# A change to a kernel

A Trainium2 kernel in Tile for eight cores. Each change is traced through the code before it is run; then its result is given, and at the end why.

## The inputs

From the reference program:

~~~python
D_MODEL = 2048
BATCH = 1
SEQ = 256
DEPTH = 1
HEAD_DIM = 128
A_Q_HEADS = 8
A_KV_HEADS = 2
A_WINDOW = 128
A_BLOCK = 128
B_HEADS = 8
GRID_W = 64
B_WIN_R = 8
B_WIN_C = 16
B_QBLK_R = 8
B_QBLK_C = 16
D_FF = 5632
MACARON_W = 0.5
RMS_EPS = 1e-6
NEG_INF = -1e30
A_Q_W = A_Q_HEADS * HEAD_DIM
A_KV_W = A_KV_HEADS * HEAD_DIM
B_W = B_HEADS * HEAD_DIM
IN_PROJ_W = A_Q_W + 2 * A_KV_W + 3 * B_W + 2 * D_MODEL
kernel_name = "hybrid_window_gqa_natten2d_macaron"
_drawn_inputs = setup_float32
def setup_float32(seed: int = 0) -> dict:
    key = jax.random.key(0)
    ks = jax.random.split(key, 20)
    f32 = jnp.float32
    def w(k, shape, fan_in):
        return jax.random.normal(k, shape, f32) * (fan_in ** -0.5)
    def gain(k):
        return 1.0 + 0.05 * jax.random.normal(k, (DEPTH, D_MODEL), f32)
    return {
        "x": jax.random.normal(ks[0], (BATCH, SEQ, D_MODEL), f32),
        "ffn1_pre_g": gain(ks[1]),
        "ffn1_w_in": w(ks[2], (DEPTH, D_MODEL, 2 * D_FF), D_MODEL),
        "ffn1_w_out": w(ks[3], (DEPTH, D_FF, D_MODEL), D_FF),
        "ffn1_post_g": gain(ks[4]),
        "mix_pre_g": gain(ks[5]),
        "w_in": w(ks[6], (DEPTH, D_MODEL, IN_PROJ_W), D_MODEL),
        "b_gate": 0.01 * jax.random.normal(ks[7], (DEPTH, 2 * D_MODEL), f32),
        "sink_a": jax.random.normal(ks[8], (DEPTH, A_Q_HEADS), f32),
        "rpb_b": 0.02 * jax.random.normal(ks[9], (DEPTH, B_HEADS, 2 * B_WIN_R - 1, 2 * B_WIN_C - 1), f32),
        "w_up_a": w(ks[10], (DEPTH, A_Q_W, D_MODEL), A_Q_W),
        "w_up_b": w(ks[11], (DEPTH, B_W, D_MODEL), B_W),
        "w_out": w(ks[12], (DEPTH, D_MODEL, D_MODEL), D_MODEL),
        "mix_post_g": gain(ks[13]),
        "ffn2_pre_g": gain(ks[14]),
        "ffn2_w_in": w(ks[15], (DEPTH, D_MODEL, 2 * D_FF), D_MODEL),
        "ffn2_w_out": w(ks[16], (DEPTH, D_FF, D_MODEL), D_FF),
        "ffn2_post_g": gain(ks[17]),
    }
def setup_float32(seed=0):
    import zlib
    import numpy as np
    out = dict(_drawn_inputs(seed))
    spreads = {}
    factors = {'b_gate': 8.0, 'rpb_b': 6.602, 'ffn2_post_g': 3.582}
    for name, (base, spread) in spreads.items():
        noise = np.random.default_rng([zlib.crc32(name.encode()), seed]).standard_normal(out[name].shape)
        drawn = base * np.exp(spread * noise) if base else spread * noise
        out[name] = __import__('jax').numpy.asarray(drawn.astype(out[name].dtype))
    for name, factor in factors.items():
        out[name] = (out[name] * factor).astype(out[name].dtype)
    return out
def setup_inputs():
    return {k: jnp.asarray(v).astype(jnp.bfloat16) for k, v in setup_float32(0).items()}
~~~

## The kernel

This version passes the check below.

~~~python
import numpy as np
import ml_dtypes
import concourse.bass as bass
from concourse import mybir
BF = mybir.dt.bfloat16
F32 = mybir.dt.float32
ACT = mybir.ActivationFunctionType
ALU = mybir.AluOpType
AX = mybir.AxisListType
NCORE = 8
D = 2048
KC = 16
FSH = 704
EPS = 1e-6
NEG = -1e30
SCALE = 128 ** -0.5
SYNC = mybir.DependencyInfo(mybir.DependencyClass.Sync, mybir.DependencyReason.DATA)
def input_shard_spec():
    c8 = ("core_a", "core_b", "hbm")
    return {
        "ffn1_w_out": (None, c8, None),
        "ffn2_w_out": (None, None, c8),
        "w_out": (None, c8, None),
        "w_up_a": (None, None, c8),
        "w_up_b": (None, None, c8),
    }
def _tables():
    p = np.arange(128)
    ident = np.eye(128, dtype=np.float32)
    anti = ident[::-1].copy()
    sel = (p[:, None] % 16 == np.arange(16)[None, :]).astype(np.float32)
    ones = np.full((128, 128), 1.0 / D, np.float32)
    const = np.concatenate([ident, anti, sel, ones], axis=1)
    q = np.arange(256)
    qc = q % 64
    cs = np.clip(qc - 8, 0, 48)
    valid = (qc[None, :] >= cs[:, None]) & (qc[None, :] < cs[:, None] + 16)
    mb = np.where(valid, 0.0, NEG).astype(np.float32)
    d = np.abs(q[:, None] - q[None, :]).astype(np.float32)
    def rev(m):
        return np.stack([m[0:128][::-1], m[128:256][::-1]], axis=1)
    per = []
    for c in range(8):
        tabs = []
        for s in range(2):
            if c < 4:
                h = 2 * c + s
                tabs.append(rev(np.where(d <= 128, -(2.0 ** -(h + 1)) * d, NEG)))
            else:
                tabs.append(rev(mb))
        tab = np.stack(tabs, axis=1).reshape(128, 1024)
        oh = (p[:, None] == 16 * c + np.arange(16)[None, :]).astype(np.float32)
        fl = np.zeros((128, 4), np.float32)
        fl[:, 0] = 1.0 if c >= 4 else 0.0
        fl[:, 1] = 1.0 if c < 4 else 0.0
        fl[:, 2] = 0.0 if c < 4 else NEG
        per.append(np.concatenate([tab, oh, fl], axis=1))
    per = np.concatenate(per, axis=0)
    return const.astype(ml_dtypes.bfloat16), per.astype(ml_dtypes.bfloat16)
def kernel(tc, ins, outs):
    with tc.sbuf_pool(name="wp", bufs=1) as wp, tc.sbuf_pool(name="ap", bufs=1) as ap, \
            tc.psum_pool(name="ps", bufs=8) as pp:
        with tc.manual_schedule():
            _body(tc, ins, outs, wp, ap, pp)
def _body(tc, ins, outs, wp, ap, pp):
    nc = tc.nc
    out = outs[0]
    const_np, per_np = _tables()
    const_d = nc.inline_tensor(const_np, name="const_tab")
    per_d = nc.inline_tensor(per_np, name="core_tab")
    rpb_pad = nc.dram_tensor("rpb_pad", [14, 128], BF)
    mm = nc.tensor.matmul
    V, S = nc.vector, nc.scalar
    def bank(dt=F32):
        return pp.tile([128, 512 if dt == F32 else 1024], dt, name="bank", tag="bank")
    def st(shape, dt, name, tag=None):
        return ap.tile(shape, dt, name=name, tag=tag or name)
    x0 = st([128, 2, 512], BF, "x0")
    nc.sync.dma_start(out=x0[:], in_=ins["x"][0].rearrange("(t p) d -> p t d", p=128)[:, :, 0:512])
    pid = nc.sync.partition_id()
    gpid = nc.gpsimd.partition_id()
    xr = st([32, D], BF, "xr", "part0")
    for t in range(2):
        nc.gpsimd.dma_start(out=xr[t * 16:(t + 1) * 16, :], in_=ins["x"][0, t * 128:(t + 1) * 128, :][bass.ds(gpid * 16, 16), :])
    rs_recv = [st([128, 4, 512], BF, f"rs{h}") for h in range(2)]
    u2t = [st([128, 8, KC, 16], BF, f"u2_{h}") for h in range(2)]
    r2b = [st([128, 8, 16], F32, f"r2b_{h}") for h in range(2)]
    r3b = [st([128, 8, 16], F32, f"r3b_{h}") for h in range(2)]
    att = [st([128, 8, 256], BF, f"att{i}") for i in range(2)]
    u3 = [a[:].rearrange("p r (c t) -> p r c t", c=KC) for a in att]
    u2 = [u[:] for u in u2t]
    fins = [u[:].rearrange("p r c t -> p r (c t)") for u in u2t]
    hnat = [r[:].rearrange("p a b -> p (a b)") for r in rs_recv]
    r0s = st([128, 8, 32], F32, "r0s")
    sqr = [st([128, 8, 2], F32, f"sqr{h}") for h in range(2)]
    wqkv = wp.tile([128, 3, KC, 256], BF, name="wqkv")
    wflat = wqkv[:].rearrange("p a c f -> p (a c f)")
    hall = wflat[:, 0:10240].rearrange("p (h r k t) -> p h r k t", h=2, r=8, k=5)
    hall5 = wflat[:, 10240:11264].rearrange("p (h a t) -> p h a t", h=2, a=4)
    shared = [t[:] for t in (*rs_recv, *u2t, *r2b, *r3b, *att, *sqr, r0s, wqkv)]
    coll = tc.collective(replica_groups=[list(range(NCORE))], shared_outs=shared, sems=60)
    with coll as cc:
        sem_iter = iter(cc.sems)
        def xfer(out_ap, in_ap, **kw):
            s = next(sem_iter)
            inc = cc.remote_dma_broadcast_einops(out_ap, in_ap, remote_sem=s, **kw)
            cc.wait_inc(s, inc, acquire=[out_ap])
        wlog = []
        def wdma(out_, in_, depth=4, after=None):
            d = nc.sync.dma_start(out=out_, in_=in_)
            if len(wlog) >= depth:
                tc.add_manual_dep(d.ins, wlog[-depth].ins.name, SYNC, reason="depth")
            if after is not None:
                tc.add_manual_dep(d.ins, after.ins.name, SYNC, reason="after")
            wlog.append(d)
        def win_loader(w):
            v = ins[w][0].rearrange("(c p) (two f) -> p c two f", p=128, two=2)
            tiles = []
            def load(c, **kw):
                t = wp.tile([128, 2 * FSH], BF, name=f"win{c}", tag=f"win{c}")
                tiles.append(t)
                wdma(t[:].rearrange("p (a f) -> p a f", a=2), v[:, c, :, bass.ds(pid * FSH, FSH)], **kw)
            return tiles, load
        wo5 = wp.tile([128, D], BF, name="wo5")
        wo = [wp.tile([128, 5, 512], BF, name=f"wo{j}") for j in range(4)]
        w1, load1 = win_loader("ffn1_w_in")
        for c in range(KC):
            load1(c, depth=3 if c < 8 else 4)
        w = ins["ffn1_w_out"]
        wdma(wo5[64:128, :], w[0, 0:64, :])
        for j in range(4):
            wdma(wo[j][:], w[0, 64:704, j * 512:(j + 1) * 512].rearrange("(k p) f -> p k f", p=128))
        wm = ins["w_in"][0].rearrange("(c p) f -> p c f", p=128)
        b4 = pid // 4
        rel = b4 * (pid % 4)
        wg = wp.tile([128, 2, KC, 256], BF, name="wg")
        wup = wp.tile([128, 2, 8, 256], BF, name="wup")
        wout = wp.tile([128, 2, D], BF, name="wout")
        def col_loads(tile, i, off):
            return [(tile[:, i, hh * 4:(hh + 1) * 4, :], wm[:, hh * 4:(hh + 1) * 4, bass.ds(off, 256)]) for hh in range(4)]
        l_qkv, l_g, l_u = [], [], []
        for i, off in enumerate([pid * 256 + b4 * 512, b4 * 1536 + rel * 256 + 1024, b4 * 2304 + rel * 256 + 1280]):
            l_qkv.append(col_loads(wqkv, i, off))
        l_qkv = [l[hh] for hh in range(4) for l in l_qkv]
        for i, off in enumerate([4608, 6656]):
            l_g += col_loads(wg, i, pid * 256 + off)
        for i, n in enumerate(["w_up_a", "w_up_b"]):
            for hh in range(2):
                l_u.append((wup[:, i, hh * 4:(hh + 1) * 4, :], ins[n][0].rearrange("(h p) f -> p h f", p=128)[:, hh * 4:(hh + 1) * 4, :]))
        for i in range(2):
            for hh in range(2):
                l_u.append((wout[:, i, hh * 1024:(hh + 1) * 1024], ins["w_out"][0, i * 128:(i + 1) * 128, hh * 1024:(hh + 1) * 1024]))
        def issue(loads, n, after=None, depth=4):
            for i in range(n):
                wdma(*loads.pop(0), after=after if i == 0 else None, depth=depth)
        issue(l_qkv, 5)
        w2, load2 = win_loader("ffn2_w_in")
        cst = st([128, 400], BF, "cst")
        S.dma_start(out=cst[:, 0:128], in_=const_d[:, 0:128])
        ident, anti, sel, onesd = cst[:, 0:128], cst[:, 128:256], cst[:, 256:272], cst[:, 272:400]
        g0 = st([16, 128], BF, "g0")
        S.dma_start(out=g0[:], in_=ins["ffn1_pre_g"][0, :].rearrange("(c p) -> c p", p=128))
        S.dma_start(out=cst[:, 128:400], in_=const_d[:, 128:400])
        per = st([128, 20], BF, "per")
        tab = st([128, 1024], BF, "tab")
        onehot = per[:, 0:16]
        wtile = st([128, 512], BF, "wtile", "P0")
        V.memset(wtile[:], 0.0)
        onesf = st([128, 128], F32, "onesf")
        V.memset(onesf[:], 1.0)
        epst = st([128, 1], F32, "epst")
        V.memset(epst[:], EPS)
        meanf = st([128, 1], F32, "meanf")
        nc.gpsimd.memset(meanf[:], 1.0 / D)
        mhalf = st([128, 2], F32, "mhalf")
        V.memset(mhalf[:], -0.5)
        dum = st([128, 1], F32, "dum")
        V.memset(dum[:], 1.0)
        def table(func):
            S.activation(dum[:], dum[:], func)
        gpb = st([128, 256], BF, "gpb")
        rpb = st([128, 2, 6, 64], BF, "rpb")
        biasb = st([128, 2, 2, 256], BF, "biasb")
        l_b = [(tab[:], per_d[bass.ds(pid * 128, 128), 0:1024])]
        for s in range(2):
            for a in range(2):
                l_b.append((rpb[a * 64:(a + 1) * 64, s, :, :], bass.AP(rpb_pad, (7 * s + a) * 128, [[1, 64], [128, 6], [1, 64]])))
        l_b.append((gpb[:], ins["ffn2_post_g"][0, bass.ds(pid * 256, 256)].partition_broadcast(128)))
        wb = bank()
        for n in [512] * 7 + [256]:
            mm(wb[:, 0:n], lhsT=wtile[:, 0:128], rhs=wtile[:, 0:n], start=True, stop=True)
        gps0 = bank(BF)
        nc.tensor.transpose(gps0[:, 0:16], g0[:], ident[0:16, 0:16])
        gt0 = st([128, 16], F32, "gt0")
        V.tensor_copy(gt0[:], gps0[:, 0:16])
        u1t = st([128, 4, 2, 128], BF, "u1", "part1")
        u1r = [u2t[i][:].rearrange("p r c t -> p (r c t)")[:, 0:1536].rearrange("p (r c t) -> p r c t", r=8, c=6) for i in range(2)]
        u1 = [u1t[:, c].rearrange("p h n -> p (h n)") for c in range(4)]
        u1 += [u1r[(c - 4) // 6][:, :, (c - 4) % 6, :].rearrange("p r (h u) -> p h r u", h=2) for c in range(4, KC)]
        residT = st([128, 2, KC, 16], F32, "residT")
        resid = [residT[:, t] for t in range(2)]
        for k2 in range(2):
            tp = bank(BF)
            for k in range(2):
                for t in range(2):
                    nc.tensor.transpose(tp[:, k * 256 + t * 128: k * 256 + (t + 1) * 128],
                                        x0[:, t, (2 * k2 + k) * 128:(2 * k2 + k + 1) * 128], ident)
            for k in range(2):
                c = k2 * 2 + k
                src = tp[:, k * 256:(k + 1) * 256]
                if k == 0:
                    V.tensor_scalar(u1[c], src, gt0[:, c:c + 1], None, ALU.mult)
                else:
                    S.activation(u1[c], src, ACT.Copy, scale=gt0[:, c:c + 1])
        def own_rows():
            tp = bank(BF)
            for c in range(KC):
                nc.tensor.transpose(tp[:, c * 32:(c + 1) * 32], xr[:, c * 128:(c + 1) * 128], ident[0:32, 0:32])
            t3 = tp[:, 0:512].rearrange("p (c t) -> p c t", c=KC)
            for i in range(2):
                cs = slice(4 + 6 * i, 10 + 6 * i)
                xa = st([128, 6, 32], BF, f"xa{i}", f"us{i}")
                V.tensor_tensor(xa[:], t3[:, cs, :], gt0[:, cs].unsqueeze(2).to_broadcast([128, 6, 32]), ALU.mult)
                xfer(u1r[i], xa[:], repeat="R p c t -> S p R c t")
            V.tensor_copy(residT[:], t3.rearrange("p c (h u) -> p h c u", h=2))
            sq0 = st([128, KC, 32], F32, "sq0", "ss_")
            S.activation(sq0[:], t3, ACT.Square)
            sr0 = st([128, 32], F32, "sr0")
            V.tensor_reduce(sr0[:], sq0[:].rearrange("p c t -> p t c"), AX.X, ALU.add)
            return sr0
        def own_norm(sr0):
            b = bank()
            mm(b[:, 0:32], lhsT=onesf[:], rhs=sr0[:], start=True, stop=True)
            rt0 = st([128, 32], F32, "rt0")
            S.activation(rt0[:], b[:, 0:32], ACT.Sqrt, bias=epst[:], scale=1.0 / D)
            table(ACT.Silu)
            V.reciprocal(rt0[:], rt0[:])
            xfer(r0s[:], rt0[:], repeat="R p t -> S p R t")
        prs = [bank() for _ in range(5)]
        def in1(c, i):
            for a in range(2):
                o = i * 128 if a == 0 else 768 + i * 128
                mm(prs[i][:, a * 256:(a + 1) * 256], lhsT=w1[c][:, o:o + 128], rhs=u1[c],
                   start=(c == 0 and a == 0), stop=(c == KC - 1), skip_group_check=True)
        K1 = 13
        for c in range(K1):
            if c == 1:
                sr0 = own_rows()
            if c == 4:
                own_norm(sr0)
                nc.gpsimd.memset(wo5[0:64, :], 0.0)
                gn = st([128, 128], BF, "gn")
                V.memset(gn[:], 0.0)
                for i, g in enumerate(["ffn1_post_g", "mix_pre_g", "mix_post_g", "ffn2_pre_g", "ffn2_post_g"]):
                    nc.gpsimd.dma_start(out=gn[i * 16:(i + 1) * 16, :], in_=ins[g][0, :].rearrange("(c p) -> c p", p=128))
                bg = ins["b_gate"][0, :].rearrange("(a f) -> a f", a=2)
                for a in range(2):
                    nc.gpsimd.dma_start(out=gn[80 + 2 * a:82 + 2 * a, :],
                                        in_=bg[a, bass.ds(gpid * 256, 256)].rearrange("(c p) -> c p", p=128))
                g4 = gpid % 4
                nc.gpsimd.dma_start(out=per[:], in_=per_d[bass.ds(gpid * 128, 128), 1024:1044])
                sink0 = st([128, 2], BF, "sink0")
                nc.gpsimd.dma_start(out=sink0[:], in_=ins["sink_a"][0, bass.ds(g4 * 2, 2)].partition_broadcast(128))
                pad = st([14, 128], BF, "pad")
                V.memset(pad[:], 0.0)
                for s in range(2):
                    nc.gpsimd.dma_start(out=pad[7 * s:7 * s + 7, 48:79],
                                        in_=ins["rpb_b"][0, bass.ds(g4 * 2 + s, 1), 4:11, :].rearrange("a r c -> (a r) c"))
                nc.gpsimd.dma_start(out=rpb_pad[:, :], in_=pad[:])
            for i in range(5):
                in1(c, i)
        r0b = st([128, 256], F32, "r0b")
        V.tensor_copy(r0b[:].rearrange("p (h r u) -> p h r u", h=2, r=8), r0s[:].rearrange("p r (h u) -> p h r u", h=2))
        rsz = [st([128, 16], F32, f"rsz{i}") for i in range(2)]
        for i in range(2):
            nc.gpsimd.memset(rsz[i][:], 0.0)
        gps = bank(BF)
        nc.tensor.transpose(gps[:, 0:128], gn[:], ident)
        gt = st([128, 84], F32, "gt")
        V.tensor_copy(gt[:], gps[:, 0:84])
        def gain(i):
            return gt[:, i * 16:(i + 1) * 16]
        def ex(g):
            return g.unsqueeze(2).to_broadcast([128, 16, 16])
        gh = st([128, 3, 16], F32, "gh")
        gg = st([128, 2, 16], F32, "gg")
        for i, (post, wgt) in enumerate([(0, 0.5), (2, 1.0), (4, 0.5)]):
            V.tensor_scalar(gh[:, i, :], gain(post), wgt, None, ALU.mult)
        for i, pre in enumerate([1, 3]):
            V.tensor_tensor(gg[:, i, :], gh[:, i, :], gain(pre), ALU.mult)
        hb = st([128, 4], F32, "hb")
        V.tensor_scalar(hb[:], gt[:, 80:84], 0.5, None, ALU.mult)
        t1 = st([128, 11, 256], BF, "t1", "tt")
        s1 = st([128, 6, 256], BF, "s1", "ss_")
        hh = st([128, 6, 256], BF, "hh")
        V.memset(hh[0:64, 0, :], 0.0)
        def glu1(i):
            V.tensor_tensor(t1[:, 1 + 2 * i:3 + 2 * i, :], prs[i][:].rearrange("p (a n) -> p a n", a=2),
                            r0b[:].unsqueeze(1).to_broadcast([128, 2, 256]), ALU.mult)
            S.activation(s1[64:128, i, :], t1[0:64, 1 + 2 * i, :], ACT.Silu)
            S.activation(s1[0:64, i + 1, :], t1[64:128, 1 + 2 * i, :], ACT.Silu)
        def mul1(i):
            V.tensor_tensor(hh[:, i, :], s1[:, i, :], t1[:, 2 * i, :], ALU.mult)
        for i in range(5):
            for c in range(K1, KC):
                in1(c, i)
            glu1(i)
            if i == 0:
                mx = bank()
                for c in range(KC):
                    mm(mx[:, 0:256], lhsT=w1[c][:, 640:768], rhs=u1[c], start=(c == 0), stop=(c == KC - 1))
                V.tensor_tensor(t1[:, 0, :], mx[:, 0:256], r0b[:], ALU.mult)
                S.activation(s1[64:128, 5, :], t1[0:64, 0, :], ACT.Silu)
                V.tensor_tensor(hh[64:128, 0, :], s1[64:128, 0, :], t1[64:128, 0, :], ALU.mult)
            elif i > 1:
                mul1(i - 1)
        mul1(4)
        mul1(5)
        table(ACT.Sqrt)
        xg = [st([128, KC, 16], F32, f"xg{t}") for t in range(2)]
        def out_mms(half, j):
            b = bank()
            sl = slice(half * 128, (half + 1) * 128)
            def f(k):
                w = wo5[:, j * 512:(j + 1) * 512] if k == 0 else wo[j][:, k - 1, :]
                return lambda: mm(b[:], lhsT=hh[:, k, sl], rhs=w, start=(k == 0), stop=(k == 5))
            return b, [f(k) for k in range(6)]
        marks = {}
        def evac_send(b, part, half, j, scale=None):
            if j % 2 == 1:
                e = S.activation(part[:, j, :], b[:], ACT.Copy, **({} if scale is None else {"scale": scale}))
            elif scale is None:
                e = V.tensor_copy(part[:, j, :], b[:])
            else:
                e = V.tensor_scalar(part[:, j, :], b[:], scale, None, ALU.mult)
            marks["part", half] = e
            xfer(rs_recv[half][:, j, :], part[:, j, :], rearrange="R (S p) f -> S (R p) f")
        def rs_norm(half, stage, nxt):
            rv = rs_recv[half]
            b = bank()
            for c in range(KC):
                mm(b[:, c * 16:(c + 1) * 16], lhsT=rv[:, c // 4, (c % 4) * 128:(c % 4 + 1) * 128], rhs=sel, start=True, stop=True)
            F3 = b[:, 0:256].rearrange("p (c t) -> p c t", c=16)
            sq = st([128, 256], BF, "sq", f"sq{half}")
            S.activation(sq[:], b[:, 0:256], ACT.Square)
            fh = st([128, 16, 16], F32, "fh", f"fh{half}")
            fg = st([128, 16, 16], F32, "fg", f"fg{half}")
            V.tensor_tensor(fg[:], F3, ex(gg[:, stage, :]), ALU.mult)
            yield
            def rsqrt(src, scale, nm):
                rt = st([128, 16], F32, "rt", f"rt{nm}{half}")
                r = st([128, 16], F32, "r", f"r{nm}{half}")
                S.activation(rt[:], src, ACT.Sqrt, bias=epst[:], scale=scale)
                V.reciprocal(r[:], rt[:])
                return r
            def pow_rsqrt(cols, rhs, nm):
                bp = bank()
                for i, a in enumerate(cols):
                    mm(bp[0:16, 0:1], lhsT=a, rhs=rhs, start=(i == 0), stop=(i == len(cols) - 1))
                rp = st([128, 1], F32, "rp", f"r{nm}{half}")
                V.tensor_scalar(rp[0:16, :], bp[0:16, 0:1], EPS, None, ALU.add)
                nc.gpsimd.tensor_tensor(rp[0:16, :], rp[0:16, :], mhalf[0:16, 0:1], ALU.pow)
                rs = rsz[half]
                V.tensor_scalar(rs[0:16, :], sel[0:16, :], rp[0:16, :], None, ALU.mult)
                return rs
            def spread(rs):
                bp = bank()
                mm(bp[:, 0:16], lhsT=onesf[:], rhs=rs[:], start=True, stop=True)
                return bp[:, 0:16]
            ud, rd, nextpre = nxt
            if stage == 0:
                b1 = bank()
                for c in range(KC):
                    mm(b1[:, 0:16], lhsT=onesd, rhs=sq[:, c * 16:(c + 1) * 16], start=(c == 0), stop=(c == KC - 1))
                r1 = rsqrt(b1[:, 0:16], 1.0, "a")[:]
                yield
            else:
                rs = pow_rsqrt([sq[:, c * 16:(c + 1) * 16] for c in range(KC)], onesd[:, 0:1], "a")
                yield
                r1 = spread(rs)
            rb = r1.unsqueeze(1).to_broadcast([128, 16, 16])
            if stage:
                r1s = st([128, 16], F32, "r1s", f"r1s{half}")
                S.activation(r1s[:], r1, ACT.Copy)
            V.tensor_tensor(fg[:], fg[:], rb, ALU.mult)
            us = st([128, 16, 16], BF, "us", f"us{half}")
            for cs in (slice(0, 8), slice(8, 16)):
                marks["us", half, stage] = V.tensor_tensor(us[:, cs, :], fg[:, cs, :], xg[half][:, cs, :], ALU.add)
                xfer(ud[half][:, :, cs, :], us[:, cs, :], repeat="R p c t -> S p R c t")
            yield
            V.tensor_tensor(fh[:], F3, ex(gh[:, stage, :]), ALU.mult)
            if stage:
                rb = r1s[:].unsqueeze(1).to_broadcast([128, 16, 16])
            V.tensor_tensor(fh[:], fh[:], rb, ALU.mult)
            h = resid[half]
            V.tensor_tensor(h, fh[:], h, ALU.add)
            sq2 = st([128, 256], F32, "sq2", f"fh{half}")
            S.activation(sq2[:], h.rearrange("p c t -> p (c t)"), ACT.Square)
            sr = st([128, 16], F32, "sr", f"sr{half}")
            V.tensor_reduce(sr[:], sq2[:].rearrange("p (c t) -> p t c", t=16), AX.X, ALU.add)
            yield
            if stage == 0:
                b2 = bank()
                mm(b2[:, 0:16], lhsT=onesf[:], rhs=sr[:], start=True, stop=True)
                r2 = rsqrt(b2[:, 0:16], 1.0 / D, "b")
            else:
                rs = pow_rsqrt([sr[:]], meanf[:, 0:1], "b")
                yield
                r2 = st([128, 16], F32, "r2c", f"r2c{half}")
                V.tensor_copy(r2[:], spread(rs))
            xfer(rd[half][:], r2[:], repeat="R p t -> S p R t")
            if nextpre is not None:
                V.tensor_tensor(xg[half][:], h, ex(gain(nextpre)), ALU.mult)
            else:
                V.tensor_copy(hbf[:, :, half, :], h)
        def step(g):
            try:
                next(g)
            except StopIteration:
                pass
        def run(fs):
            for f in fs:
                f()
        parts = [st([128, 4, 512], BF, "part", f"part{h}") for h in range(2)]
        first = [out_mms(0, j) for j in range(3)]
        for b, fs in first:
            run(fs[0:4])
        for j in range(4):
            b, fs = first[j] if j < 3 else out_mms(0, j)
            run(fs[4:6] if j < 3 else fs)
            evac_send(b, parts[0], 0, j)
            if j == 1:
                issue(l_qkv, 1, after=marks["part", 0])
                for t in range(2):
                    V.tensor_tensor(xg[t][:], resid[t], ex(gain(1)), ALU.mult)
        issue(l_qkv, 3, after=marks["part", 0])
        nA = rs_norm(0, 0, (u2, r2b, 3))
        nB = rs_norm(1, 0, (u2, r2b, 3))
        for j in range(4):
            b, fs = out_mms(1, j)
            run(fs[0:2])
            if j == 1:
                step(nA)
            run(fs[2:5])
            if j == 1:
                step(nA)
                step(nA)
            run(fs[5:6])
            evac_send(b, parts[1], 1, j)
            if j == 1:
                issue(l_qkv, 3, after=marks["us", 0, 0])
        issue(l_g, 4, after=marks["part", 1])
        issue(l_b, 5)
        vpid = V.partition_id()
        sel1 = (vpid + 6) // 8
        sels = [sel1 * (1 - vpid // 4), sel1]
        q = st([128, 2, 256], BF, "q")
        k = st([128, 2, 256], BF, "k")
        v = st([128, 2, 2, 128], BF, "v")
        def proj(half, i, s, b, o):
            for c in range(KC):
                mm(b[:, o:o + 128], lhsT=wqkv[:, i, c, s * 128:(s + 1) * 128], rhs=u2[half][:, :, c, :],
                   start=(c == 0), stop=(c == KC - 1))
        def rfl(r, half):
            return r[half][:].rearrange("p r t -> p (r t)")
        rq = [st([128, 128], F32, f"rq{half}", f"osb{half}") for half in range(2)]
        def q_evac(half, b):
            sl = slice(half * 128, (half + 1) * 128)
            V.tensor_scalar(rq[half][:], rfl(r2b, half), SCALE, None, ALU.mult)
            V.tensor_tensor(q[:, :, sl], b[:, 0:256].rearrange("p (a n) -> p a n", a=2),
                            rq[half][:].unsqueeze(1).to_broadcast([128, 2, 128]), ALU.mult)
        def kv_evac(half, b):
            sl = slice(half * 128, (half + 1) * 128)
            vT = st([128, 2, 128], BF, "vT", f"vT{half}")
            rf = rfl(r2b, half).unsqueeze(1)
            for s in range(2):
                V.tensor_tensor(k[:, s, sl], b[:, 0:256].rearrange("p (a n) -> p a n", a=2)[:, bass.ds(sels[s], 1), :], rf, ALU.mult)
            for s in range(2):
                V.tensor_tensor(vT[:, s:s + 1, :], b[:, 256:512].rearrange("p (a n) -> p a n", a=2)[:, bass.ds(sels[s], 1), :],
                                rf, ALU.mult)
            return vT
        def vtrans(half, vT):
            b = bank(BF)
            for s in range(2):
                nc.tensor.transpose(b[:, s * 128:(s + 1) * 128], vT[:, s, :], ident)
            S.activation(v[:, half, :, :].rearrange("p a b -> p (a b)"), b[:, 0:256], ACT.Copy)
        tg = st([128, 2, 2, 256], BF, "tg", "tt")
        th = st([128, 2, 2, 256], F32, "th", "x0")
        gb_ = {}
        def gates(half, a, m, lo=0, hi=KC, evac=True):
            if m == 0 and lo == 0:
                gb_[half, a] = bank()
            b = gb_[half, a]
            for c in range(lo, hi):
                mm(b[:, m * 128:(m + 1) * 128], lhsT=wg[:, a, c, m * 128:(m + 1) * 128], rhs=u2[half][:, :, c, :],
                   start=(c == 0), stop=(c == KC - 1))
            if m == 1 and evac and hi == KC:
                gates_evac(half, a)
        def gates_evac(half, a):
            b = gb_[half, a]
            sl = slice(half * 128, (half + 1) * 128)
            V.tensor_tensor(tg[:, a, :, sl], b[:, 0:256].rearrange("p (m n) -> p m n", m=2),
                            rfl(r2b, half).unsqueeze(1).to_broadcast([128, 2, 128]), ALU.mult)
        def gate_tanh(half, a):
            sl = slice(half * 128, (half + 1) * 128)
            for m in range(2):
                S.activation(th[:, a, m, sl], tg[:, a, m, sl], ACT.Tanh, bias=hb[:, 2 * a + m:2 * a + m + 1], scale=0.5)
        def scores(T):
            b = bank()
            for s in range(2):
                o = b[:, s * 256:(s + 1) * 256]
                mm(o, lhsT=anti, rhs=biasb[:, s, T, :], start=True, stop=False)
                mm(o, lhsT=q[:, s, T * 128:(T + 1) * 128], rhs=k[:, s, :], start=False, stop=True)
            mx_ = st([128, 2], F32, f"mx{T}")
            V.tensor_reduce(mx_[:], b[:].rearrange("p (s k) -> p s k", s=2), AX.X, ALU.max)
            nm = st([128, 2], F32, f"nm{T}")
            V.scalar_tensor_tensor(nm[:], mx_[:], -1.0, nsink[:], ALU.mult, ALU.min)
            return b, nm
        def softmax(T, b, nm):
            P = st([128, 2, 256], BF, f"P{T}")
            den = st([128, 2], F32, f"den{T}")
            es = st([128, 2], F32, f"es{T}")
            V.tensor_tensor(es[:], nm[:], sink[:], ALU.add)
            for s in range(2):
                S.activation(P[:, s, :], b[:, s * 256:(s + 1) * 256], ACT.Exp, bias=nm[:, s:s + 1], accum_out=den[:, s:s + 1])
                if s == 0:
                    S.activation(es[:], es[:], ACT.Exp)
            return P, den, es
        def soften(P, den, es):
            V.tensor_tensor(den[:], den[:], es[:], ALU.add)
            V.reciprocal(den[:], den[:])
            for s in range(2):
                V.tensor_scalar(P[:, s, :], P[:, s, :], den[:, s:s + 1], None, ALU.mult)
            return P
        def ptrans(T, P):
            b = bank(BF)
            for s in range(2):
                for kt in range(2):
                    nc.tensor.transpose(b[:, (2 * s + kt) * 128:(2 * s + kt + 1) * 128], P[:, s, kt * 128:(kt + 1) * 128], ident)
            PT = st([128, 2, 2, 128], BF, f"PT{T}", ["fg0", "r0b"][T])
            if T == 0:
                S.activation(PT[:].rearrange("p a b c -> p (a b c)"), b[:, 0:512], ACT.Copy)
            else:
                V.tensor_copy(PT[:].rearrange("p a b c -> p (a b c)"), b[:, 0:512])
            return PT
        def pv(T, PT):
            b = bank()
            for s in range(2):
                for kt in range(2):
                    mm(b[:, s * 128:(s + 1) * 128], lhsT=v[:, kt, s, :], rhs=PT[:, s, kt, :], start=(kt == 0), stop=(kt == 1))
            osb = st([128, 256], BF, f"osb{T}")
            marks["osb", T] = V.tensor_copy(osb[:], b[:, 0:256]) if T == 0 else S.activation(osb[:], b[:, 0:256], ACT.Copy)
            xfer(att[T][:], osb[:], repeat="R p n -> S p R n")
        mT = st([128, 2, 256], BF, "mT", "ss_")
        gy = st([128, 2, 2, 256], F32, "gy", "x1")
        def up(half, m, between=None, n=None, at=1):
            sl = slice(half * 128, (half + 1) * 128)
            b = bank()
            for a in range(2):
                for i in range(8):
                    hp, s = i // 2, i % 2
                    mm(b[:, a * 128:(a + 1) * 128], lhsT=wup[:, a, i, m * 128:(m + 1) * 128],
                       rhs=att[half][:, 4 * a + hp, s * 128:(s + 1) * 128], start=(i == 0), stop=(i == 7))
                if between and a == at == 0:
                    between(n)
            V.scalar_tensor_tensor(gy[:, :, m, sl], th[:, :, m, sl], 1.0,
                                   b[:, 0:256].rearrange("p (a n) -> p a n", a=2), ALU.add, ALU.mult)
            (nc.gpsimd if between else V).tensor_tensor(mT[:, m, sl], gy[:, 0, m, sl], gy[:, 1, m, sl], ALU.add)
            if between and at == 1:
                between(n)
        def mix_out(half):
            part = st([128, 4, 512], BF, "part", f"part{half}")
            bs = [bank() for _ in range(4)]
            for kt in range(2):
                for j in range(4):
                    mm(bs[j][:], lhsT=mT[:, kt, half * 128:(half + 1) * 128], rhs=wout[:, kt, j * 512:(j + 1) * 512],
                       start=(kt == 0), stop=(kt == 1))
            for j in range(4):
                evac_send(bs[j], part, half, j, scale=0.5)
        bq, bkv = bank(), bank()
        for c in range(KC):
            for i in range(6):
                d, o = (bq, i * 128) if i < 2 else (bkv, i * 128 - 256)
                mm(d[:, o:o + 128], lhsT=wqkv[:, i // 2, c, (i % 2) * 128:(i % 2 + 1) * 128], rhs=u2[0][:, :, c, :],
                        start=(c == 0 and i in (0, 2)), stop=(c == KC - 1), skip_group_check=True)
            if c in (0, 5):
                step(nA)
            if c in (7, 9):
                step(nB)
            if c == 9:
                step(nB)
        l_rest = l_g + l_u + l_b
        issue(l_rest, 2, after=marks["us", 1, 0], depth=7)
        issue(l_rest, 4, depth=4)
        issue(l_rest, len(l_rest) - 1, depth=3)
        issue(l_rest, 1, depth=4)
        load2(0, depth=5)
        step(nB)
        gates(0, 0, 0)
        q_evac(0, bq)
        vTA = kv_evac(0, bkv)
        b = bank()
        proj(1, 1, 0, b, 0)
        step(nB)
        proj(1, 1, 1, b, 128)
        fl = st([128, 4], F32, "fl")
        V.tensor_copy(fl[:], per[:, 16:20])
        def bias(T):
            for s in range(2):
                V.scalar_tensor_tensor(biasb[:, s, T, :], rpb[:, s, 2 - 2 * T:6 - 2 * T, :].rearrange("p r k -> p (r k)"), fl[:, 0:1],
                                       tab[:, (2 * s + T) * 256:(2 * s + T + 1) * 256], ALU.mult, ALU.add)
        bias(0)
        sink = st([128, 2], F32, "sink")
        V.tensor_scalar(sink[:], sink0[:], fl[:, 1:2], fl[:, 2:3], ALU.mult, ALU.add)
        nsink = st([128, 2], F32, "nsink")
        V.tensor_scalar(nsink[:], sink[:], -1.0, None, ALU.mult)
        bias(1)
        table(ACT.Exp)
        proj(1, 2, 0, b, 256)
        vtrans(0, vTA)
        proj(1, 2, 1, b, 384)
        vTB = kv_evac(1, b)
        b = bank()
        proj(1, 0, 0, b, 0)
        e0 = softmax(0, *scores(0))
        proj(1, 0, 1, b, 128)
        q_evac(1, b)
        P0 = soften(*e0)
        vtrans(1, vTB)
        gates(0, 0, 1, evac=False)
        l1 = scores(1)
        gates(0, 1, 0, 0, 4)
        PT0 = ptrans(0, P0)
        e1 = softmax(1, *l1)
        gates(0, 1, 0, 4, 12)
        pv(0, PT0)
        for c in range(1, 4):
            load2(c, after=marks["osb", 0])
        gates_evac(0, 0)
        P1 = soften(*e1)
        gates(0, 1, 0, 12)
        gates(0, 1, 1)
        gate_tanh(0, 0)
        gates(1, 0, 0, 0, 4)
        PT1 = ptrans(1, P1)
        gates(1, 0, 0, 4, 12)
        gate_tanh(0, 1)
        pv(1, PT1)
        load2(4, after=marks["osb", 1], depth=3)
        gates(1, 0, 0, 12)
        gates(1, 0, 1)
        gate_tanh(1, 0)
        up(0, 0)
        up(0, 1)
        mix_out(0)
        hbf = st([128, KC, 2, 16], BF, "hbf", "k")
        nA = rs_norm(0, 1, (u3, r3b, None))
        nB = rs_norm(1, 1, (u3, r3b, None))
        for c in range(5, 9):
            load2(c, after=marks["part", 0], depth=3)
        gates(1, 1, 0)
        gates(1, 1, 1)
        step(nA)
        gate_tanh(1, 1)
        up(1, 0, step, nA, at=0)
        up(1, 1, step, nA, at=0)
        table(ACT.Silu)
        for c in range(9, KC):
            load2(c, depth=3, after=marks["us", 0, 1] if c == 9 else None)
        mix_out(1)
        wv = ins["ffn2_w_out"][0].rearrange("(r f) n -> r f n", r=8)
        w5 = wo5[:, 0:1024].rearrange("p (a n) -> p a n", a=4)
        wo_ = [wo[r // 2][:].rearrange("p k f -> p (k f)")[:, (r % 2) * 1280:(r % 2 + 1) * 1280].rearrange("p (k n) -> p k n", k=5)
               for r in range(8)]
        def load_w2o(after):
            for r in range(8):
                wdma(wo_[r], wv[r, 64:704, :].rearrange("(k p) n -> p k n", p=128), after=after if r == 0 else None)
            for a in range(4):
                wdma(w5[:, a, :], wv[:, a * 16:(a + 1) * 16, :], depth=6)
        t2 = st([128, 2, 11, 128], BF, "t2", "tt")
        s2 = st([128, 2, 6, 128], BF, "s2", "ss_")
        groups = [(0, 4), (4, 8), (8, 11)]
        def lw2(c, n):
            o = 640 if n == 0 else ((n - 1) // 2 * 128 if n % 2 else 768 + (n - 2) // 2 * 128)
            return w2[c][:, o:o + 128]
        def glu2(half, g, b):
            lo, hi = groups[g]
            n = hi - lo
            sl = slice(half * 128, (half + 1) * 128)
            t, s = t2[:, half], s2[:, half]
            V.tensor_tensor(t[:, lo:hi, :], b[:, 0:n * 128].rearrange("p (a n) -> p a n", a=n),
                            rfl(r3b, half).unsqueeze(1).to_broadcast([128, n, 128]), ALU.mult)
            if g == 0:
                S.activation(s[64:128, 5, :], t[0:64, 0, :], ACT.Silu)
            for i in [[0, 1], [2, 3], [4]][g]:
                S.activation(s[64:128, i, :], t[0:64, 1 + 2 * i, :], ACT.Silu)
                S.activation(s[0:64, i + 1, :], t[64:128, 1 + 2 * i, :], ACT.Silu)
            if g == 0:
                hl = st([128, 128], BF, "hl", f"us{half}")
                V.tensor_tensor(hl[64:128, :], s[64:128, 0, :], t[64:128, 0, :], ALU.mult)
            ks = [[1], [2, 3], [4, 5]][g]
            for kk in ks:
                V.tensor_tensor(hh[:, kk, sl], s[:, kk, :], t[:, 2 * kk, :], ALU.mult)
            if g == 0:
                xfer(hall5[:, half], hl[64:128, :].rearrange_multi_partition("(a p) t -> a p t", a=4), repeat="R a p t -> S (R p) a t")
            xfer(hall[:, half, :, ks[0] - 1:ks[-1], :], hh[:, ks[0]:ks[-1] + 1, sl], repeat="R p k t -> S p R k t")
        bs = [bank() for _ in groups]
        for c in range(KC):
            for n in range(11):
                mm(bs[n // 4][:, (n % 4) * 128:(n % 4 + 1) * 128], lhsT=lw2(c, n), rhs=u3[0][:, :, c, :],
                   start=(c == 0 and n % 4 == 0), stop=(c == KC - 1), skip_group_check=True)
            if c in (1, 4, 5):
                step(nA)
            if c in (6, 8, 10):
                step(nB)
            if c == 10:
                step(nB)
                load_w2o(marks["us", 1, 1])
        step(nB)
        step(nB)
        for g in range(3):
            glu2(0, g, bs[g])
        for g, (lo, hi) in enumerate(groups):
            b = bank()
            for i in range(hi - lo):
                for c in range(KC):
                    mm(b[:, i * 128:(i + 1) * 128], lhsT=lw2(c, lo + i), rhs=u3[1][:, :, c, :],
                       start=(c == 0), stop=(c == KC - 1))
            glu2(1, g, b)
            if g == 0:
                tps = [bank(BF) for _ in range(2)]
                hn = st([32, D], BF, "hn", "part0")
                for c in range(KC):
                    nc.tensor.transpose(tps[c // 8][0:32, (c % 8) * 128:(c % 8 + 1) * 128],
                                        hbf[:, c, :, :].rearrange("p a t -> p (a t)"), ident)
                S.activation(hn[:, 0:1024], tps[0][0:32, :], ACT.Copy)
                S.activation(hn[:, 1024:2048], tps[1][0:32, :], ACT.Copy)
            if g == 1:
                for half in range(2):
                    xfer(hnat[half], hn[half * 16:(half + 1) * 16, :], repeat="R p f -> S (R p) f")
        table(ACT.Sqrt)
        epsd = st([128, 1], F32, "epsd")
        V.memset(epsd[:], D * EPS)
        gp = st([128, 256], F32, "gp", "q")
        V.tensor_scalar(gp[:], gpb[:], 0.5 * D ** 0.5, None, ALU.mult)
        fgs = [st([128, 256], BF, f"fgs{h}", f"P{h}") for h in range(2)]
        ssl = [st([128, 2], F32, f"ssl{h}") for h in range(2)]
        sjunk = st([128, 256], BF, "sjunk", "osb0")
        V.memset(ssl[0][:], 0.0)
        def out2(half, lo, hi, early=False):
            b = bank()
            tiles = [(hall5[:, half, a, :], w5[:, a, lo:hi]) for a in range(4)]
            tiles += [(hall[:, half, r, k, :], wo_[r][:, k, lo:hi]) for k in range(5) for r in range(8)]
            for i, (l, r) in enumerate(tiles):
                mm(b[:, lo:hi], lhsT=l, rhs=r, start=(i == 0), stop=(i == len(tiles) - 1))
            if early:
                return b
            out2_send(half, lo, hi, b)
        def out2_send(half, lo, hi, b):
            S.activation(sjunk[:, lo:hi], b[:, lo:hi], ACT.Square, accum_out=ssl[half][:, (lo > 0):(lo > 0) + 1])
            marks["fgs"] = V.tensor_tensor(fgs[half][:, lo:hi], b[:, lo:hi], gp[:, lo:hi], ALU.mult)
            if hi == 256:
                xfer(sqr[half][:], ssl[half][:], repeat="R p f -> S p R f")
            xfer(fins[half][:, :, lo:hi], fgs[half][:, lo:hi], repeat="R p f -> S p R f")
        def finish(half):
            s = st([128, 1], F32, f"fs{half}")
            V.tensor_reduce(s[:], sqr[half][:].rearrange("p a b -> p (a b)"), AX.X, ALU.add)
            rt = st([128, 1], F32, f"frt{half}")
            S.activation(rt[:], s[:], ACT.Sqrt, bias=epsd[:])
            r = st([128, 1], F32, f"fr{half}")
            V.reciprocal(r[:], rt[:])
            y = st([128, D], BF, f"y{half}", f"x{half}")
            F = fins[half].rearrange("p r f -> p (r f)")
            tmp = st([128, 1024], BF, f"ft{half}", ["part1", "tab"][half])
            o = out[0, half * 128:(half + 1) * 128, :]
            q_ = [slice(i * 512, (i + 1) * 512) for i in range(4)]
            for i in (2, 3):
                S.activation(tmp[:, (i - 2) * 512:(i - 1) * 512], F[:, q_[i]], ACT.Copy, scale=r[:])
            for i in range(2):
                V.scalar_tensor_tensor(y[:, q_[i]], F[:, q_[i]], r[:], hnat[half][:, q_[i]], ALU.mult, ALU.add)
            nc.gpsimd.tensor_tensor(y[:, q_[2]], tmp[:, 0:512], hnat[half][:, q_[2]], ALU.add)
            return o, y, q_, tmp
        def last_add(half, y, q_, tmp):
            V.tensor_tensor(y[:, q_[3]], tmp[:, 512:1024], hnat[half][:, q_[3]], ALU.add)
        def store(o, y, q_, engs, after=None):
            for i, e in enumerate(engs):
                d = e.dma_start(out=o[:, q_[i]], in_=y[:, q_[i]])
                if after is not None:
                    tc.add_manual_dep(d.ins, after.ins.name, SYNC, reason="later")
        out2(0, 0, 256)
        b1 = out2(1, 0, 192, early=True)
        *ya, tmp = finish(0)
        out2_send(1, 0, 192, b1)
        last_add(0, *ya[1:], tmp)
        out2(1, 192, 256)
        store(*ya, [nc.sync] * 4, after=marks["fgs"])
        *yb, tmp = finish(1)
        last_add(1, *yb[1:], tmp)
        store(*yb, [nc.sync, nc.sync, nc.gpsimd, nc.scalar])
~~~

## The check

Each version is built for the chip and then run in the instruction-level simulator with its race detector on. The run must end, and the outputs must be finite and agree with the reference within bounds. A version can fail by a data race, a semaphore race, a deadlock, NaN or inf, wrong values, a read of memory that it has not written, or a refusal by the build. The simulator fills memory that was never written with NaN and refuses most reads of bytes that still belong to an earlier tile. Tile gives a tile its slot at its first write; tiles of one tag take their slots in the order in which the code first writes them, while other ready work may be reordered; a deadlock over slots is found when the kernel is built.

## Change 1, to the kernel above

~~~diff
--- before.py
+++ after.py
@@ -379,14 +379,14 @@
                 yield
                 r1 = spread(rs)
             rb = r1.unsqueeze(1).to_broadcast([128, 16, 16])
-            if stage:
-                r1s = st([128, 16], F32, "r1s", f"r1s{half}")
-                S.activation(r1s[:], r1, ACT.Copy)
             V.tensor_tensor(fg[:], fg[:], rb, ALU.mult)
             us = st([128, 16, 16], BF, "us", f"us{half}")
             for cs in (slice(0, 8), slice(8, 16)):
                 marks["us", half, stage] = V.tensor_tensor(us[:, cs, :], fg[:, cs, :], xg[half][:, cs, :], ALU.add)
                 xfer(ud[half][:, :, cs, :], us[:, cs, :], repeat="R p c t -> S p R c t")
+            if stage:
+                r1s = st([128, 16], F32, "r1s", f"r1s{half}")
+                S.activation(r1s[:], r1, ACT.Copy)
             yield
             V.tensor_tensor(fh[:], F3, ex(gh[:, stage, :]), ALU.mult)
             if stage:
@@ -562,10 +562,13 @@
                     mm(b[:, a * 128:(a + 1) * 128], lhsT=wup[:, a, i, m * 128:(m + 1) * 128],
                        rhs=att[half][:, 4 * a + hp, s * 128:(s + 1) * 128], start=(i == 0), stop=(i == 7))
                 if between and a == at == 0:
+                    if m == 1:
+                        V.scalar_tensor_tensor(gy[:, 0, m, sl], th[:, 0, m, sl], 1.0, b[:, 0:128], ALU.add, ALU.mult)
                     between(n)
-            V.scalar_tensor_tensor(gy[:, :, m, sl], th[:, :, m, sl], 1.0,
-                                   b[:, 0:256].rearrange("p (a n) -> p a n", a=2), ALU.add, ALU.mult)
-            (nc.gpsimd if between else V).tensor_tensor(mT[:, m, sl], gy[:, 0, m, sl], gy[:, 1, m, sl], ALU.add)
+            a0 = 1 if between and m == 1 else 0
+            V.scalar_tensor_tensor(gy[:, a0:2, m, sl], th[:, a0:2, m, sl], 1.0,
+                                   b[:, a0 * 128:256].rearrange("p (a n) -> p a n", n=128), ALU.add, ALU.mult)
+            (nc.gpsimd if between and m == 0 else V).tensor_tensor(mT[:, m, sl], gy[:, 0, m, sl], gy[:, 1, m, sl], ALU.add)
             if between and at == 1:
                 between(n)
         def mix_out(half):
@@ -594,7 +597,6 @@
         issue(l_rest, 4, depth=4)
         issue(l_rest, len(l_rest) - 1, depth=3)
         issue(l_rest, 1, depth=4)
-        load2(0, depth=5)
         step(nB)
         gates(0, 0, 0)
         q_evac(0, bq)
@@ -632,22 +634,19 @@
         gates(0, 1, 0, 0, 4)
         PT0 = ptrans(0, P0)
         e1 = softmax(1, *l1)
-        gates(0, 1, 0, 4, 12)
+        gates(0, 1, 0, 4)
         pv(0, PT0)
-        for c in range(1, 4):
+        for c in range(4):
             load2(c, after=marks["osb", 0])
         gates_evac(0, 0)
         P1 = soften(*e1)
-        gates(0, 1, 0, 12)
         gates(0, 1, 1)
         gate_tanh(0, 0)
         gates(1, 0, 0, 0, 4)
         PT1 = ptrans(1, P1)
-        gates(1, 0, 0, 4, 12)
+        gates(1, 0, 0, 4)
         gate_tanh(0, 1)
         pv(1, PT1)
-        load2(4, after=marks["osb", 1], depth=3)
-        gates(1, 0, 0, 12)
         gates(1, 0, 1)
         gate_tanh(1, 0)
         up(0, 0)
@@ -656,7 +655,7 @@
         hbf = st([128, KC, 2, 16], BF, "hbf", "k")
         nA = rs_norm(0, 1, (u3, r3b, None))
         nB = rs_norm(1, 1, (u3, r3b, None))
-        for c in range(5, 9):
+        for c in range(4, 9):
             load2(c, after=marks["part", 0], depth=3)
         gates(1, 1, 0)
         gates(1, 1, 1)
@@ -709,14 +708,12 @@
             for n in range(11):
                 mm(bs[n // 4][:, (n % 4) * 128:(n % 4 + 1) * 128], lhsT=lw2(c, n), rhs=u3[0][:, :, c, :],
                    start=(c == 0 and n % 4 == 0), stop=(c == KC - 1), skip_group_check=True)
-            if c in (1, 4, 5):
+            if c in (1, 3, 5):
                 step(nA)
-            if c in (6, 8, 10):
+            if c in (6, 7, 9, 11):
                 step(nB)
-            if c == 10:
-                step(nB)
+            if c == 9:
                 load_w2o(marks["us", 1, 1])
-        step(nB)
         step(nB)
         for g in range(3):
             glu2(0, g, bs[g])
~~~

### Trace

**Step 1. The hunks, in order.**
- Hunk 1 moves the `r1s` allocation and its `S.activation(r1s[:], r1, ACT.Copy)` below the two `us` sends. It touches the bank behind `r1` and tags `r1s0`/`r1s1`.
- Hunk 2 changes `up`. With `between`, `at == 0` and `m == 1`, the a=0 half of `gy` is computed before `between(n)`; the later op covers `a0:2`, and the `mT` add goes to Vector when `m == 1`.
- Hunk 3 removes `load2(0, depth=5)`.
- Hunk 4 merges gate ranges (4..12, 12..16 into 4..16), moves `load2(0)` into the loop after `pv(0)`, and drops `load2(4)` after `pv(1)`.
- Hunk 5 changes `range(5, 9)` to `range(4, 9)`.
- Hunk 6 changes the step schedule of `nA` and `nB` in the first FFN2 loop, moves `load_w2o` to c == 9, and deletes one of two trailing `step(nB)` calls.

**Step 2. Hunk 1: is `r1` still intact when it is copied?** In stage 1, `r1 = spread(rs)` is `bp[:, 0:16]`, written by one matmul. Its readers are `V.tensor_tensor(fg[:], fg[:], rb, ALU.mult)` and the copy. The copy still traces before the `yield`, so no later `bank()` call in the text can precede it, and the slot is released only after both readers. Both readers share a bank on two engines; Tile serialises same-bank pairs of engines. `r1s` is written before `rb = r1s[:]...` reads it after the yield. The hunk holds.

**Step 3. Hunk 2: shapes and bank use.** The calls with `between` are `up(1, 0, step, nA, at=0)` and `up(1, 1, step, nA, at=0)`.
- m=0: no early op, and a0 = 0. The operands are `gy[:, 0:2, 0, sl]` and `b[:, 0:256]` with n=128, giving a=2. This equals the old form, and the add stays on gpsimd in SBUF.
- m=1: after the a=0 matmuls, Vector reads `b[:, 0:128]` as [128,128] against `th[:, 0, 1, 128:256]`, also [128,128]. Then a0 = 1: `b[:, 128:256]` becomes [128,1,128], matching `gy[:, 1:2, 1, sl]`.
- `up(0, m)` has `between=None`, so a0 = 0 and the add is on Vector.

Does the a=1 group's `start=True` harm the a=0 sum? The Trainium skill's PSUM page states that `first_mm` clears bits over the bank, not data, and the a=0 group has already ended at i=7. The Vector read against the next matmuls in that bank is serialised as a tracked same-bank pair. The early op has one PSUM tensor input, within the Vector rule. `th[:, 0, 1, 128:256]` comes from `gate_tanh(1, 0)`, traced earlier. All of `gy` is written before the add.

**Step 4. Hunks 3 to 5: loads and gates.** `load` appends to `tiles`, so `w2[c]` needs ascending c. The new order is 0..3, 4..8, 9..15: sixteen tiles with right indices. The marks exist: `marks["osb", 0]` is set in `pv(0, PT0)` just above, and `marks["part", 0]` is set again in `mix_out(0)`. `win0` is last read under its first name by the FFN1 matmuls, long before. With `load2(0)` gone from the early place, `wlog` merely has different predecessors for the depth edges; each edge goes from an earlier DMA to a later one, so no cycle arises.

Gates: `gates(0, 1, 0, 0, 4)` runs c=0..3 with start at c=0; `gates(0, 1, 0, 4)` runs c=4..15 with stop at 15. `m == 0` triggers no evacuation. `gates(0, 1, 1)` then evacuates. `gates(1, 0, 0, ...)` has the same shape. Every c is covered once.

**Step 5. Hunk 6: how many segments does a stage-1 `rs_norm` have?** The yields met with `stage == 1` are:
1. after `V.tensor_tensor(fg[:], F3, ...)`;
2. after `pow_rsqrt(..., "a")`;
3. after the `us` sends;
4. after `V.tensor_reduce(sr[:], ...)`;
5. after `pow_rsqrt([sr[:]], meanf[:, 0:1], "b")`.

The tail after yield 5 holds `r2`, `xfer(rd[half][:], r2[:], ...)` and, since `nextpre` is None, `V.tensor_copy(hbf[:, :, half, :], h)`. Six `next` calls are therefore needed.

**Step 6. Count for `nA`.** One `step(nA)` after `gates(1, 1, 1)`, one inside each of `up(1, 0)` and `up(1, 1)`, giving three. In the loop, c = 1, 3, 5 give three more. That totals six, so the tail runs at c = 5. `marks["us", 0, 1]` is set by the third step in `up(1, 1)`, before `load2(9)` uses it.

**Step 7. Count for `nB`.** The generator is rebuilt by `nB = rs_norm(1, 1, (u3, r3b, None))`; the earlier steps belong to the stage-0 object. No step of the new one occurs before the FFN2 loop.
- c=6: first segment, up to yield 1.
- c=7: yield 2.
- c=9: yield 3, so `marks["us", 1, 1]` is set. `if c == 9: load_w2o(...)` stands below it and finds the stage-1 entry.
- c=11: yield 4.
- after the loop, the single remaining `step(nB)`: yield 5.

That is five. The old text had c=6, 8, 10, 10 and two trailing calls, which is six. Is there another step later? The printed remainder has `glu2`, the g loop, `out2`, `finish` and `store`; none calls `step`. The tail of `nB` never runs.

**Step 8. What the missing tail leaves unwritten.** For half 1, `xfer(rd[half][:], ...)` with `rd = r3b` is the only writer of `r3b[1]`; stage 0 writes `r2b`. `glu2(1, 0, b)` reads `rfl(r3b, half)` in `V.tensor_tensor(t[:, lo:hi, :], ...)`, so it reads `r3b[1]` with no write behind it on any core.

Also `hbf[:, :, 1, :]` is never written. `hbf` uses tag `"k"`, the slot of the attention keys `k`. The g == 0 transposes read `hbf[:, c, :, :]` with both halves, so they touch bytes not written under that tile's name.

No wait is left hanging: `xfer` makes both the send and the `wait_inc`, and both are absent together. The semaphore pool has spare entries and simply yields one fewer.

**Step 9. Weighing.** Hunks 1 to 5 hold as traced. The lost sixth step of `nB` is certain on every schedule. The first consumer is the Vector multiply in `glu2(1, 0)` reading never-written `r3b[1]`, followed by the transposes over half of `hbf` in the old `k` slot. If the read were let through, NaN would follow in the half-1 hidden values, but the unwritten read comes first. A failure by a read of unwritten memory is the forecast.

Verdict before the run: it reads memory that it has not written, or goes out of bounds (chance of passing: 2 in 100).

### Result

The version read memory that it had not written, or went out of bounds.

~~~text
concourse.bass_interp.WorkerFailure: Worker process crashed during simulation: 1 (exit code 1), 2 (exit code 1), 3 (exit code 1), 4 (exit code 1), 5 (exit code 1), 6 (exit code 1), 7 (exit code 1), 8 (exit code 1)
Worker 1 raised RuntimeError: Attempt to read data for sbuf tensor r3b_1_121 (id: 15) accessed memory that's uninitialized
(The other workers' errors are in this exception's `raised`, and on stderr.)
~~~

## Trying a fix

Steps 7 and 8 found this fault. The tensor `r3b_1_121` that worker 1 names is `r3b[1]`, left unwritten by the missing sixth `step(nB)`. A repair must supply that step before `glu2(1, 0, b)`; restoring the deleted trailing call keeps the new in-loop schedule.

~~~diff
--- before.py
+++ after.py
@@ -716,4 +716,5 @@
                 load_w2o(marks["us", 1, 1])
         step(nB)
+        step(nB)
         for g in range(3):
             glu2(0, g, bs[g])
~~~

The sixth call runs the tail of `nB`, which sends `r3b[1]` and writes `hbf[:, :, 1, :]` before their readers. It adds one bank and one semaphore, as the passing kernel did; the order of bank allocations in this loop is again the passing one. The risk is a second fault hidden in the moved `r1s` copy, the split `gy` product or the moved loads, but each was traced without finding one. Chance of passing: 93 in 100.

The patched version passed the check.

The run confirms that the sixth `next` is enough for the simulator; the patched version was not run on a chip. This cures the fault, since the tail's send and copy are issued again. It gives up the change's single trailing `step(nB)`; the steps at 6, 7, 9 and 11 stay. A call just before the loop that holds `glu2(1, g, b)` would likely also serve. Hunks 1 to 5 passed only together.

## Why change 1 failed

A generator that emits instructions emits its tail only at the `next` call that follows its last yield, so n yields need n + 1 calls. The rule comes from Python and from `step`, which makes one `next` call each time. Before the change, two calls after the loop completed the count for `nB`. On a chip the second half would be scaled by leftover SBUF bytes, and half of `hbf` would hold leftover bytes of its slot (not run).

The trace in hindsight. Steps 5 and 7 decided it. Recounting gives the same figures, and six for `nA` (three before the loop, then c = 1, 3, 5). Step 9's named first consumer fits the message, which names the buffer and no instruction, so that reader stays likely. The second fault in step 8, the unwritten half of `hbf`, has the same missing tail as its cause and is gone from the patched version. The spare semaphores of step 8 recount as 48 uses of 60 with the tail and 47 without. The pass of the patched version, which keeps hunks 1 to 5, agrees with steps 2 to 4, though it tests those hunks only together.

To carry over. When a change reschedules the steps of a generator that emits instructions, count its yields on the branch taken, add one for the tail, and compare with the steps given to each object, trailing calls included, because `step` swallows `StopIteration`, which hides a surplus call, and no line of the kernel reports an unfinished generator.
